# A change to a kernel

A Trainium2 kernel in Tile. Each change is traced through the code before it is run; then its result is given, and at the end why.

## The inputs

From the reference program:

~~~python
D_MODEL = 1024
BATCH = 1
SEQ = 1024
DEPTH = 1
HEAD_DIM = D_MODEL // 16
ATTN_HEADS = 6
ATTN_WIDTH = ATTN_HEADS * HEAD_DIM
ATTN_PATTERNS = ((128, 1), (512, 4), (2048, 16))
HEADS_PER_PATTERN = ATTN_HEADS // len(ATTN_PATTERNS)
CONV_GROUPS = 4
CONV_WIDTH = CONV_GROUPS * HEAD_DIM
CONV_TAPS = 31
LRU_HEADS = 6
LRU_WIDTH = LRU_HEADS * HEAD_DIM
LRU_CONV_TAPS = 4
LRU_C = 8.0
MIX_WIDTH = ATTN_WIDTH + CONV_WIDTH + LRU_WIDTH
D_FF = 4 * D_MODEL
RMS_EPS = 1e-6
LN_EPS = 1e-5
Q0 = 0
K0 = Q0 + ATTN_WIDTH
V0 = K0 + ATTN_WIDTH
CA0 = V0 + ATTN_WIDTH
CG0 = CA0 + CONV_WIDTH
LG0 = CG0 + CONV_WIDTH
LX0 = LG0 + LRU_WIDTH
IN_COLS = LX0 + LRU_WIDTH
DEPTH_2 = 2
N_META = 16
POOL_WIDTH = D_MODEL // 2
POOL_WINDOWS = (2, 4, 8, 16)
POOL_GROUPS = len(POOL_WINDOWS)
POOL_GROUP_DIM = POOL_WIDTH // POOL_GROUPS
N_HEADS = 8
QK_NOPE_DIM = 64
QK_ROPE_DIM = 32
QK_HEAD_DIM = QK_NOPE_DIM + QK_ROPE_DIM
V_HEAD_DIM = 64
MLA_WIDTH = N_HEADS * V_HEAD_DIM
KV_LORA_RANK = 256
def setup_inputs(seed=0):
    out = dict(first_inputs(seed))
    for name, value in second_inputs(seed + 1).items():
        if name != "x":
            out[name + "_2"] = value
    return out
def setup_inputs(seed=0):
    import zlib
    import numpy as np
    out = dict(_drawn_inputs(seed))
    spreads = {}
    factors = {'norm1_g': 5.015,
     'conv_dw_b': 4.877,
     'conv_ln_g': 7.251,
     'conv_ln_b': 8.0,
     'lru_ba': 8.0,
     'lru_bx': 8.0,
     'norm2_g': 3.235,
     'final_g': 2.85,
     'meta_tokens_2': 4.621,
     'norm_gain_2': 8.0,
     'pool_scale_2': 8.0,
     'q_a_norm_gain_2': 8.0,
     'kv_a_norm_gain_2': 8.0,
     'w_q_b_2': 2.707,
     'q_norm_gain_2': 8.0,
     'k_norm_gain_2': 8.0}
    for name, (base, spread) in spreads.items():
        noise = np.random.default_rng([zlib.crc32(name.encode()), seed]).standard_normal(out[name].shape)
        drawn = base * np.exp(spread * noise) if base else spread * noise
        out[name] = __import__('jax').numpy.asarray(drawn.astype(out[name].dtype))
    for name, factor in factors.items():
        out[name] = (out[name] * factor).astype(out[name].dtype)
    return out
~~~

## The kernel

This version passes the check below. Parts that the changes do not touch are left out, as marked.

~~~python
import math
from types import SimpleNamespace
from contextlib import ExitStack
import numpy as np
import concourse.bass as bass
import concourse.tile as tile
from concourse import mybir
from concourse._compat import with_exitstack
F32 = mybir.dt.float32
F32R = mybir.dt.float32r
BF = mybir.dt.bfloat16
I32 = mybir.dt.int32
AF = mybir.ActivationFunctionType
OP = mybir.AluOpType
AX = mybir.AxisListType.X
P = 128
S = 1024
# ... lines 18 to 28 left out
COLS = [("n1", 8), ("n2", 8), ("fg", 8), ("ng0", 8), ("ng1", 8),
        ("cw", 62), ("cb", 2), ("lng", 2), ("lnb", 2),
        ("lw", 12), ("lb", 3), ("ba", 3), ("bx", 3), ("lam", 3),
# ... lines 32 to 40 left out
def f(t):
    return t.bitcast(F32)
class B:
    def __init__(self, ctx, tc, ins, out, debug=None):
        self.tc = tc
        self.nc = tc.nc
        self.i = ins
        self.out = out
        self.debug = debug
        E = ctx.enter_context
        self.cp = E(tc.tile_pool(name="cst", bufs=1))
        self.wp = E(tc.tile_pool(name="w", bufs=3))
        self.up = E(tc.tile_pool(name="u", bufs=NU))
        self.sp = E(tc.tile_pool(name="s", bufs=NS))
        self.ddp = E(tc.tile_pool(name="d", bufs=ND))
        self.tp = E(tc.tile_pool(name="t", bufs=2))
        self.pp = E(tc.tile_pool(name="ps", bufs=5, space=bass.MemoryType.PSUM))
        self.dp = E(tc.tile_pool(name="dr", bufs=1, space=bass.MemoryType.DRAM))
        self.n = 0
        self.bg = []
        self.rate = 0
        self.woff = WOF0
# ... lines 63 to 66 left out
    def u(self, name, shape=(P, L2), dt=F32):
        return self.up.tile(list(shape), dt, name=self.nm(name), tag="u")
    def ur(self, name, shape=(P, L2)):
        return self.u(name, shape, F32R)
    def s(self, name, shape=(P, 512), dt=F32):
        return self.sp.tile(list(shape), dt, name=self.nm(name), tag="s")
    def sr(self, name, shape=(P, 512)):
        return self.s(name, shape, F32R)
    def c(self, name, shape, dt=F32):
        return self.cp.tile(list(shape), dt, name=name)
    def tiny(self, name, shape=(P, 16), dt=F32):
        n = int(np.prod(shape[1:]))
        tag, bufs = ("t16", 16) if n <= 16 else (("t88", 6) if n <= 88 else ("t225", 1))
        return self.tp.tile(list(shape), dt, name=self.nm(name), tag=tag, bufs=bufs)
    def vt(self, name, shape=(P, NT2, 65), dt=F32R):
        return self.up.tile(list(shape), dt, name=self.nm(name), tag="v", bufs=4)
    def mmb(self, name="mm", shape=(P, 512)):
        return self.pp.tile(list(shape), F32, name=self.nm(name), tag="mm", bufs=NMM)
    def axb(self, name="ax", shape=(P, 512)):
        return self.pp.tile(list(shape), F32, name=self.nm(name), tag="ax", bufs=8 - NMM)
    def col(self, name, j=0):
        return self.cols[:, COFF[name] + j:COFF[name] + j + 1]
    def w(self, src, width=1024, hi_eng=None):
        nc = self.nc
        with self.tc.high_priority(offset=self.woff):
            raw = self.wp.tile([P, width], F32, name=self.nm("wr"), tag="wr", bufs=2, padded_shape=[P, 1024]) if False else \
                self.wp.tile([P, 1024], F32, name=self.nm("wr"), tag="wr", bufs=NWR)
            nc.sync.dma_start(raw[:, :width], src)
            hi = self.wp.tile([P, 1024], F32R, name=self.nm("wh"), tag="wh", bufs=NWH)
            lo = self.wp.tile([P, 1024], F32R, name=self.nm("wl"), tag="wl", bufs=NWH)
            nc.scalar.activation(hi[:, :width], raw[:, :width], AF.Copy)
            self.loe.tensor_tensor(lo[:, :width], raw[:, :width], f(hi[:, :width]), op=OP.subtract)
        return hi, lo
    def mm3(self, ps, terms, first=True, last=True):
        nc = self.nc
        n = len(terms)
        for q, (wh, wl, xh, xl) in enumerate(terms):
# ... lines 104 to 106 left out
    def projm(self, wh, wl, wk, xh, xl, chunks):
        pss = []
        for c0, n in chunks:
# ... lines 110 to 112 left out
            pss.append(ps)
        return pss
    def proj(self, wh, wl, wk, xh, xl, chunks, evac):
        for ci, (c0, n) in enumerate(chunks):
# ... lines 117 to 120 left out
            self.pump(self.rate)
    def projkm(self, wh, wl, wk, xh, xl, chunks):
        pss = [self.mmb() for _ in chunks]
# ... lines 124 to 129 left out
    def projk(self, wh, wl, wk, xh, xl, chunks, evac):
        pss = self.projkm(wh, wl, wk, xh, xl, chunks)
        for ci, (ps, (c0, n)) in enumerate(zip(pss, chunks)):
            evac(ci, c0, n, ps[:, :n])
    def pump(self, n):
        wait = []
        while n > 0 and len(wait) < len(self.bg):
            g = next(g for g in self.bg if g not in wait)
            v = next(g, 0)
            if v == 0:
                self.bg.remove(g)
            elif v == YD:
                wait.append(g)
            else:
                n -= v or 1
    def flush(self, k=0):
        while len(self.bg) > k:
            for _ in self.bg.pop(0):
                pass
    def gsplit(self, hi, lo, src, gcol):
        nc = self.nc
        nc.scalar.activation(hi, src, AF.Copy, scale=gcol)
        nc.vector.scalar_tensor_tensor(lo, src, gcol, f(hi), op0=OP.mult, op1=OP.subtract)
    def rsqrt(self, y, x, n, name):
# ... lines 154 to 158 left out
        for _ in range(3):
# ... lines 160 to 190 left out
            tt(e, e, q, op=OP.mult)
            ts(e, e, 1.0 / j, None, op0=OP.add)
        tt(e, e, r, op=OP.mult)
        ts(z, lam, -1.0, 0.0, op0=OP.mult, op1=OP.max)
        stt(out, e, 2.0, z, op0=OP.mult, op1=OP.add)
# ... lines 196 to 204 stand in the diff
            self.nc.vector.tensor_copy(t[:tiles[-1][1], len(tiles) - 1:len(tiles)], ps[:tiles[-1][1], len(tiles) - 1:len(tiles)])
        self.nc.vector.tensor_copy(t[:, :8], ps[:, :8])
        return t
    def bcast(self, dst, colt, tiles, pin=False):
        nc = self.nc
        g = 4
        for b in range(0, len(tiles), g):
# ... lines 212 to 214 left out
            for q, (c0, n) in enumerate(part):
                ins = nc.tensor.transpose(ps[:, c0 - base:c0 - base + n],
                                          colt[:n, b + q:b + q + 1].to_broadcast([n, P]), self.ident[:n, :n])
                if pin and b + q == 0:
                    self.tc.keep_in_program_order(ins)
            wd = part[-1][0] + part[-1][1] - base
            nc.scalar.activation(dst[:, base:base + wd], ps[:, :wd], AF.Copy)
    def consts(self):
# ... lines 223 to 225 left out
        self.ones = self.c("ones", (P, 1))
        nc.vector.memset(self.ones, 1.0)
        warm = self.c("warm", (P, 1))
        nc.scalar.activation(warm, self.ones, AF.Copy)
# ... lines 230 to 242 left out
    def shift_rows(self):
# ... lines 244 to 247 left out
        nc.scalar.activation(self.selr, self_f, AF.Copy)
# ... lines 249 to 253 left out
        nc.scalar.activation(qh, qp, AF.Copy)
# ... lines 255 to 258 left out
    T1 = [(128 * j, 128) for j in range(8)]
    T2 = [(128 * j, 128) for j in range(8)] + [(1024, 16)]
    def block1(self):
        nc, tc = self.nc, self.tc
        col = self.col
        with ExitStack() as c1:
            self.c1p = c1.enter_context(tc.tile_pool(name="c1", bufs=1, reuse_waits="tile"))
            self._block1()
    def _block1(self):
        nc, tc = self.nc, self.tc
        col = self.col
        xh, xl = [], []
        acc = self.u("acc")
        wk = lambda k: slice(128 * k, 128 * k + 128)
        win = self.i["w_in"]
        pss = [self.mmb() for _ in range(4)]
        w0 = []
        def wload(m, parts):
            raw = self.wp.tile([P, 1024], F32, name=self.nm("wr"), tag="wr", bufs=NWR)
            hi = self.wp.tile([P, 1024], F32R, name=self.nm("wh"), tag="wh", bufs=NWH)
            lo = self.wp.tile([P, 1024], F32R, name=self.nm("wl"), tag="wl", bufs=NWH)
            w0.append((hi, lo))
            wd = 1024 // parts
            for q in range(parts):
# ... lines 283 to 285 left out
                nc.scalar.activation(hi[:, c], raw[:, c], AF.Copy)
                nc.vector.tensor_tensor(lo[:, c], raw[:, c], f(hi[:, c]), op=OP.subtract)
                yield 2
        def xload(k, parts):
            x = self.u("x")
            h, l = self.ur("xh"), self.ur("xl")
            xh.append(h)
            xl.append(l)
# ... lines 294 to 297 left out
            for c0, n in CH1:
                self.gsplit(h[:, c0:c0 + n], l[:, c0:c0 + n], x[:, c0:c0 + n], col("n1", k))
            yield 2
            if k == 0:
                nc.scalar.activation(acc[:, :S], x[:, :S], AF.Square)
            else:
                q = self.u("sq")
                nc.scalar.activation(q[:, :S], x[:, :S], AF.Square)
                self.last_x = nc.vector.tensor_tensor(acc[:, :S], acc[:, :S], q[:, :S], op=OP.add)
# ... lines 307 to 309 left out
        gx0, gw0 = xload(0, 2), wload(11, WP0)
        next(gx0)
        for _ in gw0:
            pass
# ... lines 314 to 316 left out
        for _ in wload(9, 2):
            pass
        for g in (gx0, gx1):
            for _ in g:
                pass
# ... lines 322 to 329 left out
        for k in range(2, 8):
            for _ in xload(k, 1):
                pass
# ... lines 333 to 339 left out
        cs = self.colsum(acc, self.T1)
        st = self.tiny("st")
        nc.vector.tensor_scalar(st[:, :8], cs[:, :8], 1.0 / D, 1e-6, op0=OP.mult, op1=OP.add)
# ... lines 343 to 347 left out
        self.bcast(zs, inv, self.T1, pin=True)
# ... lines 349 to 351 left out
        uc = [self.u("uc") for _ in range(2)]
        for ct in range(2):
            sg = self.u("sg")
            def ev_g(ci, c0, n, ps, sg=sg):
                scaled(sg[:, c0:c0 + n], ps, c0, n)
                nc.scalar.activation(sg[:, c0:c0 + n], sg[:, c0:c0 + n], AF.Sigmoid)
            def ev_a(ci, c0, n, ps, ct=ct, sg=sg):
                scaled(uc[ct][:, c0:c0 + n], ps, c0, n)
                self.last_uc = nc.vector.tensor_tensor(uc[ct][:, c0:c0 + n], uc[ct][:, c0:c0 + n], sg[:, c0:c0 + n], op=OP.mult)
            if ct == 0:
# ... lines 362 to 366 left out
                self.proj(wh, wl, wk, xh, xl, CH1[1:], ev_g)
                wh, wl = wpre[1]
                self.proj(wh, wl, wk, xh, xl, CH1, ev_a)
        self.woff = WOFF
        self.loe = nc.vector
# ... lines 372 to 379 stand in the diff
                                               op0=OP.mult, op1=OP.add)
                yield 1.3
        self.rate = 0
        self.bg.append(conv_bg(0))
        self.bg.append(conv_bg(1))
        self.rate = RATE1 * 0.1
        sp = self.tiny("sp")
        lam = self.cols[:, COFF["lam"]:COFF["lam"] + 3]
        with tc.issue_after(self.last_x.ins):
            self.softplus_neg(sp[:, 0:3], lam, 3)
            nc.vector.tensor_scalar(sp[:, 8:11], sp[:, 0:3], 4.0, None, op0=OP.mult)
            nc.vector.tensor_scalar(sp[:, 12:15], sp[:, 0:3], -8.0, None, op0=OP.mult)
# ... lines 392 to 401 stand in the diff
            yield YD
            self.bcast(mub, st, self.T1, pin=PIN)
            yield 1.2
            q0, q1 = self.u("q"), self.u("q")
            for ct, q in ((0, q0), (1, q1)):
# ... lines 407 to 415 stand in the diff
            yield 1.2
            self.rsqrt(inv[:, :8], st[:, :8], 8, "r")
            rb = self.u("rb")
            yield YD
            self.bcast(rb, inv, self.T1, pin=PIN)
            yield 1.2
            for ct in range(2):
                a = cv[ct]
# ... lines 424 to 443 stand in the diff
                ins = nc.tensor.matmul(pa, gw[:, 128 * i:128 * i + 128], uu[:, c0:c0 + n], start=True, stop=True)
                if c0 == 0 and PIN:
                    tc.keep_in_program_order(ins)
                nc.scalar.activation(r[:, c0:c0 + n], pa, AF.Sigmoid, bias=col("ba", i))
# ... lines 448 to 456 stand in the diff
            yield 1.1
            yield YD
            nc.vector.scalar_tensor_tensor(th[:, :S], a[:, :S], 1.0, th[:, :S], op0=OP.add, op1=OP.mult)
            yield 1.3
            nc.vector.tensor_tensor(ig[:, :S], ig[:, :S], th[:, :S], op=OP.mult)
            yield 1.1
            nc.vector.tensor_tensor_scan(uu[:, :S], a[:, :S], ig[:, :S], 0.0, op0=OP.mult, op1=OP.add)
            yield 2.4
            gl = lg[i]
            nc.scalar.activation(r[:, :S], gl[:, :S], AF.Square)
            yield YD
            nc.vector.scalar_tensor_tensor(r[:, :S], r[:, :S], 1.0 / 0.044715, gl[:, :S], op0=OP.add, op1=OP.mult)
            nc.scalar.activation(r[:, :S], r[:, :S], AF.Sigmoid, scale=2.0 * math.sqrt(2.0 / math.pi) * 0.044715)
            nc.vector.tensor_tensor(gl[:, :S], gl[:, :S], uu[:, :S], op=OP.mult)
            yield 2.4
            yield YD
            nc.vector.tensor_tensor(gl[:, :S], gl[:, :S], r[:, :S], op=OP.mult)
# ... lines 474 to 479 stand in the diff
                t = self.u(kind)
                lst.append(t)
# ... lines 482 to 488 stand in the diff
        ghi = {}
        def mix_in(k):
            t = self.d("mx")
            nc.sync.dma_start(t[:, :S], mixd[k])
            h, l = self.ur("mh"), self.ur("ml")
# ... lines 494 to 496 left out
        def wa_gen():
            for m in range(8):
# ... lines 499 to 501 left out
                X2.append(x)
                wh, wl = self.w(self.i["w_out_a"][m], 640)
                for c in CH1:
                    def ev(ci, c0, n, ps, x=x, xs=xs):
                        nc.vector.tensor_tensor(x[:, c0:c0 + n], ps, xs[:, c0:c0 + n], op=OP.add)
                    self.proj(wh, wl, wk, [ghi[k][0] for k in (5, 6, 7, 3, 4)], [ghi[k][1] for k in (5, 6, 7, 3, 4)], [c], ev)
                    yield 1
# ... lines 509 to 517 stand in the diff
            if stp == (1, 1, 0):
                mix_in(3)
                mix_in(4)
            if stp[0] == 2:
                next(wa)
        self.attn1(xh, xl, wk, win, scaled, hook)
        self.attn1_end(ghi, wa)
        for _ in wa:
            pass
        xh, xl = [], []
        acc = self.u("acc")
        for m in range(8):
# ... lines 530 to 538 left out
            for c0, n in CH1:
                self.gsplit(h[:, c0:c0 + n], l[:, c0:c0 + n], x[:, c0:c0 + n], col("n2", m))
            xh.append(h)
            xl.append(l)
            if m == 0:
                nc.scalar.activation(acc[:, :S], x[:, :S], AF.Square)
            else:
                q = self.u("sq")
                nc.scalar.activation(q[:, :S], x[:, :S], AF.Square)
                nc.vector.tensor_tensor(acc[:, :S], acc[:, :S], q[:, :S], op=OP.add)
        NB = 32 // KB
        MU = 8 // KB
        fft = {}
        def up(b, j, pss=None):
            if pss is None:
                wh, wl = self.w(self.i["w_up"][b * KB + j])
# ... lines 555 to 567 left out
            else:
                for ci, (c0, n) in enumerate(CH1):
                    ev(ci, c0, n, pss[ci])
        def tail(bs):
            ks = [(b, j) for b in bs for j in range(KB)]
# ... lines 573 to 579 left out
        def down(b):
            for m in range(8):
                if m % MU == 0:
                    wh, wl = self.w(self.i["w_down"][b * KB + m // MU])
                off = (m % MU) * 128 * KB
# ... lines 585 to 587 left out
                self.proj(wh, wl, lambda k: slice(off + 128 * k, off + 128 * k + 128),
                          [fft[b, j][0] for j in range(KB)], [fft[b, j][1] for j in range(KB)], CH1, ev)
        first = []
        for j in range(2):
            wh, wl = self.w(self.i["w_up"][j])
            first.append((self.projm if j else self.projkm)(wh, wl, wk, xh, xl, CH1))
        cs = self.colsum(acc, self.T1)
        st = self.tiny("st")
        nc.vector.tensor_scalar(st[:, :8], cs[:, :8], 1.0 / D, 1e-6, op0=OP.mult, op1=OP.add)
        inv = self.tiny("inv")
        self.rsqrt(inv[:, :8], st[:, :8], 8, "r")
        self.bcast(zs, inv, self.T1)
        for j in range(KB):
            up(0, j, first[j] if j < 2 else None)
        self.b2_prep()
        for b in range(NB - 3):
            up(b + 1, 0)
            down(b)
            for j in range(1, KB):
                up(b + 1, j)
        for b in (NB - 2, NB - 1):
            for j in range(KB):
# ... lines 610 to 612 left out
    def attn1(self, xh, xl, wk, win, scaled, hook):
        nc, tc = self.nc, self.tc
        col = self.col
        bmf = [self.u("bm", (P, 1024)) for _ in range(2)]
        bm = self.c1p.tile([P, 6, 256], BF, name="bm")
        nc.sync.dma_start(bmf[0][:, :768], self.i["cst"][:, 256:256 + 768])
# ... lines 619 to 625 stand in the diff
        nc.sync.dma_start(e2f, self.i["e2"])
        nc.vector.tensor_copy(e2, e2f)
        QH, QL, KH, KL, VH, VL = {}, {}, {}, {}, {}, {}
        MX = {}
        Mts = []
        def mxg(g, d):
            mx = self.tiny("mx", (P, 16))
            yield YD
            for j in range(2):
                R = slice(64 * j, 64 * j + 64)
                per = 2 if g < 2 else 4
                W = 256 if g < 2 else 128
                for b in range(0, 8, per):
# ... lines 639 to 641 left out
                    for a in range(per):
# ... lines 643 to 646 left out
                        nc.tensor.matmul(pw[:, a, o0:W], QH[g][R, 128 * tq:128 * tq + 128], KH[g][R, ks:128 * tq + 128],
                                         start=True, stop=False)
                        nc.tensor.matmul(pw[:, a, o0:W], idb, bm[:, 2 * g + j, 256 - (W - o0):256],
# ... lines 650 to 657 left out
            yield YD
# ... lines 659 to 661 left out
            nc.scalar.activation(mt, ps[:, :P], AF.Copy)
# ... lines 663 to 666 left out
            if g == 0:
                Mts.append(mr)
# ... lines 669 to 673 left out
        def shg():
            Mt = Mts[0]
            yield 0.1
            for g, (wnd, d) in enumerate(PATTERNS):
                nc.scalar.activation(sha[32 * g:32 * g + 2, :].rearrange("p (r l) -> p r l", r=d),
                                     Mt.rearrange("p (l r) -> p r l", r=d), AF.Copy, scale=-1.0)
        def chained():
            while mgs:
                yield from mgs.pop(0)
        chain = None
        for kind, g in [("q", 0), ("k", 0), ("q", 1), ("k", 1), ("q", 2), ("k", 2), ("v", 0), ("v", 1), ("v", 2)]:
            d = PATTERNS[g][1]
            if True:
# ... lines 687 to 695 left out
                if kind != "v":
                    h, l = self.ur(kind + "h"), self.ur(kind + "l")
                    for c0 in (0, 512):
                        nc.scalar.activation(h[:, c0:c0 + 512], t[:, c0:c0 + 512], AF.Copy)
                        nc.vector.tensor_tensor(l[:, c0:c0 + 512], t[:, c0:c0 + 512], f(h[:, c0:c0 + 512]), op=OP.subtract)
                    (QH if kind == "q" else KH)[g] = h
                    (QL if kind == "q" else KL)[g] = l
                else:
# ... lines 704 to 706 left out
                    for b in range(2):
# ... lines 708 to 711 left out
                        nc.scalar.activation(h[:, 4 * b:4 * b + 4, :, 0:64], pvw, AF.Copy)
                        nc.vector.tensor_tensor(l[:, 4 * b:4 * b + 4, :, 0:64], pvw, f(h[:, 4 * b:4 * b + 4, :, 0:64]), op=OP.subtract)
                    VH[g], VL[g] = h, l
                if kind == "k":
                    mg = mxg(g, d)
                    mgs.append(mg)
                    if g == 2:
                        mgs.append(shg())
                    if chain is None or chain not in self.bg:
                        chain = chained()
                        self.bg.insert(0, chain)
        for _ in chain:
            pass
        if chain in self.bg:
            self.bg.remove(chain)
# ... lines 727 to 734 left out
        for j in range(2):
            QZ.append((self.d("qzh", (P, S), F32R), self.d("qzl", (P, S), F32R)))
            for t in QZ[j]:
                nc.gpsimd.memset(f(t[64 - 64 * j:128 - 64 * j, :]), 0.0)
        steps = [(g, j, b) for g in range(3) for j in range(2) for b in range(0, 8, 2 if g < 2 else 4)]
        state = {}
        def s_part(g, j, b):
            R = slice(64 * j, 64 * j + 64)
# ... lines 743 to 750 stand in the diff
            if per == 2:
                pw = ps.rearrange("p (o a w) -> p a o w", o=2, a=2)
            else:
                pw = ps.rearrange("p (a o w) -> p a o w", o=1, a=4)
            for a in range(per):
# ... lines 756 to 762 left out
                nc.tensor.matmul(out, KH[g][:, ksl], qv(qzh), start=True, stop=False)
                nc.tensor.matmul(out, KH[g][:, ksl], qv(qzl), start=False, stop=False)
                nc.tensor.matmul(out, KL[g][:, ksl], qv(qzh), start=False, stop=False)
# ... lines 766 to 771 left out
            if per == 2:
                wd = 256 + 128 * sum(nx)
                assert nx in ([True, True], [True, False])
                nc.scalar.activation(p[:, 0:256], ps[:, 0:256], AF.Exp, scale=0.125, bias=col("bo", 2 * g + j))
                nc.scalar.activation(p[:, 256:wd], ps[:, 256:wd], AF.Exp, scale=0.125, bias=col("bp", 2 * g + j))
            else:
                nc.scalar.activation(p, ps, AF.Exp, scale=0.125, bias=col("bo", 2 * g + j))
# ... lines 779 to 781 left out
        def o_part(stp, sp):
            g, j, b = stp
            ph, pl, nx, per = sp
            d = PATTERNS[g][1]
            R = slice(64 * j, 64 * j + 64)
            if b == 0:
                if j == 0:
                    self.yatt.append(self.u("ya"))
                state["ob"] = [self.mmb("ob") for _ in range(2)]
# ... lines 791 to 795 left out
            for a in range(per):
# ... lines 797 to 802 left out
                for (qt, o0, nq) in runs:
                    oo = ob[qt // 4][0:65, 128 * (qt % 4):128 * (qt % 4) + 128 * nq].rearrange("p (o w) -> p o w", o=nq)
                    hh = pvw(ph)[:, a, o0:o0 + nq, :]
                    ll = pvw(pl)[:, a, o0:o0 + nq, :]
                    nc.tensor.matmul(oo, vh, hh, start=False, stop=False)
                    nc.tensor.matmul(oo, vh, ll, start=False, stop=False)
                    nc.tensor.matmul(oo, vl, hh, start=False, stop=(kt % 4 == 3 and qt == kt and o0 + nq == 1))
            for c in range(2):
# ... lines 811 to 814 left out
                if d == 1:
                    yv = y[R, 512 * c:512 * c + 512]
                    lv = lrow[32 * j:32 * j + 1, 512 * c:512 * c + 512]
                    ov, olv = o[0:64, :], o[64:65, :]
                else:
                    yv = y[R, :S].rearrange("p (l r) -> p r l", r=d)[:, rr * c:rr * c + rr, :]
# ... lines 821 to 823 left out
                nc.scalar.activation(yv, ov, AF.Copy)
# ... lines 825 to 829 left out
        for stp in steps:
            pend.append((stp, s_part(*stp)))
            if len(pend) > LAG1:
                o_part(*pend.pop(0))
            hook(stp)
        for t in pend:
            o_part(*t)
    def attn1_end(self, ghi, wa):
# ... lines 838 to 850 left out
        for _ in range(NWA):
            next(wa)
        hl = [(self.ur("mh"), self.ur("ml")) for _ in range(3)]
        for c0, n in CH1:
            ps = self.axb("rb")
            self.tc.keep_in_program_order(nc.tensor.matmul(ps, self.e2, rh[:, c0:c0 + n], start=True, stop=True))
            for g in range(3):
# ... lines 858 to 860 left out
                nc.scalar.activation(h[:, c0:c0 + n], y[:, c0:c0 + n], AF.Copy)
# ... lines 862 to 870 left out
    def d(self, name, shape=(P, L2), dt=F32):
        return self.ddp.tile(list(shape), dt, name=self.nm(name), tag="d")
    def b2_prep(self):
        nc = self.nc
        col = self.col
# ... lines 876 to 893 left out
        ts(ang, ang, float(NM), col("invf"), op0=OP.add, op1=OP.mult)
# ... lines 895 to 906 left out
        ts(k, k, col("sgn"), None, op0=OP.mult)
# ... lines 908 to 918 left out
    def b2_first(self, m, x):
        nc = self.nc
        col = self.col
        h, l = self.ur("xh"), self.ur("xl")
        for c0, n in CH1:
            self.gsplit(h[:, NM + c0:NM + c0 + n], l[:, NM + c0:NM + c0 + n], x[:, c0:c0 + n], self.fgng[:, m:m + 1])
        self.gsplit(h[:, 0:NM], l[:, 0:NM], self.meta[:, m, :], col("ng0", m))
        self.xg[0].append(h)
        self.xg[1].append(l)
        if m == 0:
            self.acc1, self.acc2 = self.u("acc1"), self.u("acc2")
            q1, q2 = self.acc1, self.acc2
            nc.gpsimd.memset(q1[:, :NM], 0.0)
        else:
            q1, q2 = self.u("sq1"), self.u("sq2")
        nc.scalar.activation(q1[:, NM:], x[:, :S], AF.Square)
        nc.scalar.activation(q2[:, NM:], x[:, :S], AF.Square, scale=col("fg", m))
        nc.scalar.activation(q2[:, :NM], self.meta[:, m, :], AF.Square)
        if m:
            nc.vector.tensor_tensor(self.acc1[:, NM:], self.acc1[:, NM:], q1[:, NM:], op=OP.add)
            nc.vector.tensor_tensor(self.acc2, self.acc2, q2, op=OP.add)
    def b2_hres(self, X2):
        nc = self.nc
        col = self.col
        cs1 = self.colsum(self.acc1, self.T2)
# ... lines 944 to 948 left out
        cs2 = self.colsum(self.acc2, self.T2)
# ... lines 950 to 960 left out
        def hres_bg():
            for m in range(8):
                t = self.d("hr")
                nc.vector.tensor_copy(t[:, :NM], self.meta[:, m, :])
                nc.vector.scalar_tensor_tensor(t[:, NM:], X2[m][:, :S], col("fg", m), i1b[:, NM:], op0=OP.mult, op1=OP.mult)
                nc.sync.dma_start(self.hd[0][m], t)
                yield 1
        self.bg.append(hres_bg())
        self.rate = 1
    def layer(self, l):
        nc = self.nc
        col = self.col
# ... lines 973 to 980 left out
        def scale_cols(accsum, n, name):
            zc = self.zc
            cs = self.colsum(accsum, T2)
            v = self.tiny("v")
            nc.vector.tensor_tensor(v[:, :9], zc[:, :9], zc[:, :9], op=OP.mult)
            nc.vector.scalar_tensor_tensor(v[:, :9], cs[:, :9], 1.0 / n, v[:, :9], op0=OP.mult, op1=OP.mult)
# ... lines 987 to 991 left out
        def lat(m0, cnt, gname, name, n, CC=CHF):
            hs, ls = [], []
            acc = self.u("acc")
            if CC[0][0]:
                nc.gpsimd.memset(acc[:, :CC[0][0]], 1.0)
            for m in range(cnt):
                wh, wl = self.w(win[m0 + m])
                h, lo = self.ur(name + "h"), self.ur(name + "l")
                def ev(ci, c0, nn, ps):
                    self.gsplit(h[:, c0:c0 + nn], lo[:, c0:c0 + nn], ps, col(gname, m))
                    if m == 0:
                        nc.scalar.activation(acc[:, c0:c0 + nn], ps, AF.Square)
                    else:
                        q = self.s("sq")
                        nc.scalar.activation(q[:, :nn], ps, AF.Square)
                        nc.vector.tensor_tensor(acc[:, c0:c0 + nn], acc[:, c0:c0 + nn], q[:, :nn], op=OP.add)
# ... lines 1008 to 1019 left out
        def rope(t, cs, q0=0):
# ... lines 1021 to 1033 left out
        wh, wl = self.w(win[2])
# ... lines 1035 to 1076 left out
        wh, wl = self.w(self.i[f"wk_{l}"])
# ... lines 1078 to 1111 left out
        wh, wl = self.w(self.i[f"wv_{l}"])
        for j, (c0, n) in enumerate(T2):
# ... lines 1114 to 1135 left out
        th, tl, mp = [], [], {}
# ... lines 1137 to 1186 left out
        cs = trig()
# ... lines 1188 to 1229 left out
        self.rate = RATE2
# ... lines 1231 to 1237 left out
        for g in (3, 2, 1, 0):
            wh, wl = self.w(win[9 + g])
            uu = self.u("up")
# ... lines 1241 to 1262 left out
        self.rate = 0
        for _ in att.run():
            pass
        for _ in self.om_pair(l, 3):
# ... lines 1267 to 1269 left out
        late = []
# ... lines 1271 to 1291 left out
        if not last:
            acc = self.u("acc")
# ... lines 1294 to 1314 left out
        if not last:
            def chain():
                cs = self.colsum(acc, T2)
# ... lines 1318 to 1324 left out
    def rlgrp(self, l, h0, h1):
# ... lines 1326 to 1328 left out
        R = slice(16 * h0, 16 * h1)
        rl = self.tiny("rl", (P, 65))
        nc.vector.reciprocal(rl[R, :nl], self.lcol[R, :nl])
        rlh = self.tiny("rlh", (P, 65), F32R)
        rll = self.tiny("rll", (P, 65), F32R)
        nc.vector.tensor_copy(rlh[R, :nl], rl[R, :nl])
        nc.vector.tensor_tensor(rll[R, :nl], rl[R, :nl], f(rlh[R, :nl]), op=OP.subtract)
# ... lines 1336 to 1339 left out
    def om_pair(self, l, m):
# ... lines 1341 to 1349 left out
        self.oh.append(h)
        self.ol.append(lo)
        prev = None
        for c0, n in CM:
            ps = self.mmb("rb")
            nc.tensor.matmul(ps[:, :n], self.ep[:, m, :], self.rh[:, c0:c0 + n], start=True, stop=True)
            nc.vector.tensor_tensor(o[:, c0:c0 + n], ps[:, :n], o[:, c0:c0 + n], op=OP.mult)
            nc.scalar.activation(h[:, c0:c0 + n], o[:, c0:c0 + n], AF.Copy)
# ... lines 1358 to 1362 left out
    def attn2(self, l, fr, fill):
# ... lines 1364 to 1375 left out
        def prep(hd):
# ... lines 1377 to 1393 left out
            for src, h, lo, e, CC in ((kf, kh, kl, hd, CHF), (qf, qh, ql, 8 + hd, CQ)):
                for c0, n in CC:
                    ps = self.mmb("fp")
                    R = src.shape[0]
                    nc.tensor.matmul(ps[0:R, :n], self.esel[:, e, 0:R], fr[:, c0:c0 + n], start=True, stop=True)
                    nc.vector.tensor_tensor(src[:, c0:c0 + n], ps[0:R, :n], src[:, c0:c0 + n], op=OP.mult)
                    nc.scalar.activation(h[0:R, c0:c0 + n], src[:, c0:c0 + n], AF.Copy)
                    nc.vector.tensor_tensor(lo[:, c0:c0 + n], src[0:96, c0:c0 + n], f(h[0:96, c0:c0 + n]), op=OP.subtract)
                    yield
            for p_, j in ((P, slice(0, 8)), (NM, slice(8, 9))):
                nc.scalar.activation(vh[:p_, j, 0:64], vf[:p_, j, :], AF.Copy)
# ... lines 1405 to 1407 left out
            for i, (q0, n) in enumerate(QT):
                ke = q0 + n
                for ci, k0 in enumerate(range(0, ke, 512)):
                    k1 = min(ke, k0 + 512)
                    ps = self.mmb("mx")
                    dg = max(k0, q0)
                    has = dg < k1
                    nc.tensor.matmul(ps[:n, :k1 - k0], qh[0:96, q0:q0 + n], kh[0:96, k0:k1], start=True, stop=True)
                    if has:
                        z0 = 512 + k0 - q0
# ... lines 1418 to 1431 left out
            nc.scalar.activation(mt[:nq, :], ps[:nq, :P], AF.Copy)
# ... lines 1433 to 1437 left out
        for hd in range(8):
            for c0, n in CQ:
                js = [j for j in range(NT2) if 128 * j < c0 + n]
                for j in js:
                    steps.append((hd, c0, n, j, j == js[-1]))
        per = len(steps) // 8
        nmx = sum((q0 + n + 511) // 512 for q0, n in QT)
        state = {}
        def s_part(hd, c0, n, j, lastj):
# ... lines 1447 to 1458 left out
            def evac():
# ... lines 1460 to 1463 left out
                nc.scalar.activation(p[:kn, :w], st[:kn, :w], AF.Exp, scale=SC)
                state["i"] = i = state.get("i", -1) + 1
                if i % PHD < PHA:
                    nc.scalar.activation(ph[:kn, :w], p[:kn, :w], AF.Copy)
# ... lines 1468 to 1472 left out
        def o_part(step, sp):
            hd, c0, n, j, lastj = step
            ph, pl, kn, s0, w = sp
# ... lines 1476 to 1487 left out
            def post():
                if not lastj:
                    return
                nc.scalar.activation(osb[:, c0:c0 + n], ob[0:65, :n], AF.Copy)
# ... lines 1492 to 1501 left out
        def run():
# ... lines 1503 to 1509 left out
            for i, stp in enumerate(steps):
                hd, q = stp[0], i % per
                if q == 0:
                    if gen is not None:
                        for _ in gen:
                            pass
                    gen = prep(hd + 1) if hd < 7 else None
                    used = 0
                    cost = [0.1 * FPC] * (len(CHF) + len(CQ)) + [1] * (nmx + 4)
                    total = sum(cost)
                sm, evac, w = s_part(*stp)
                om, post = o_part(*pend.pop(0)) if len(pend) >= LAG else ([], None)
                for x in sm:
                    x()
                pend.append((stp, evac()))
                goal = (units - keep) * (i + 1) // len(steps)
                while done < min(units, goal - FSP // 2):
# ... lines 1527 to 1532 left out
                if hd == 6 and q == RLQ:
                    self.rlgrp(l, 0, 6)
                if hd == 7 and q == OMQ:
                    omg = (x for j in range(3) for x in self.om_pair(l, j))
                if hd == 7 and q >= OMQ:
                    next(omg, 0)
                want = total * max(0, q + 1 - PSL) // (per - PTL)
                while gen is not None and used < want:
                    used += cost.pop(0) if cost else 1
                    if next(gen, 0) == 0:
                        gen = None
                while done < min(units, goal):
                    done += 1
                    next(fill, 0)
            for _ in omg:
                pass
# ... lines 1549 to 1568 left out
    def b2_consts(self):
        nc = self.nc
        self.bo = self.c2p.tile(list((P, 7, 9)), F32R, name="bo")
# ... lines 1572 to 1574 left out
        self.esel = self.c2p.tile(list((89, 16, 97)), F32R, name="esel")
# ... lines 1576 to 1579 left out
        nc.sync.dma_start(ef[:, :776], self.i["esel"][:, 776:1552])
        nc.vector.tensor_copy(self.esel[:, 8:16, :], ef[:, :776].rearrange("p (a b) -> p a b", a=8))
        self.mz = self.c2p.tile([P, 640], BF, name="mz")
        nc.gpsimd.memset(self.mz[:, 0:512], 0.0)
        nc.vector.tensor_copy(self.mz[:, 512:640], self.mk[:, 1, :])
        self.ep = self.c2p.tile(list((72, 4, P)), F32R, name="ep")
# ... lines 1586 to 1592 stand in the diff
    a = np.arange(128)
    cst = np.zeros((128, 256 + 1536), np.float32)
    cst[:, 0:128] = np.eye(128)
    sw = (a // 32) * 32 + (a % 32 + 16) % 32
    cst[sw, 128 + a] = 1.0
# ... lines 1598 to 1600 left out
    for g, (_, d) in enumerate(PATTERNS):
# ... lines 1602 to 1646 left out
    ic = np.ones((4, 16), np.float32)
# ... lines 1648 to 1652 left out
    return dict(bo=bo.reshape(128, 63), esel=esel.reshape(89, 1552), ep=ep.reshape(72, 512), icnt=icnt, cst=cst, qp=qp, sel1=sel1, e2=e2, mask=mask.reshape(128, 384))
def _layout(x):
# ... lines 1655 to 1661 left out
    wd = x["w_down"][0].reshape(32 // KB, KB, 128, KB, 8 // KB, 128)
    A["w_down"] = np.ascontiguousarray(wd.transpose(0, 3, 2, 4, 1, 5)).reshape(32, 128, 1024)
    A["w_tail"] = _tiles(x["w_down"][0][26 * 128:], 8, 6)
    lw = np.zeros((128, 768), np.float32)
    for q, nm in enumerate(("lru_wa", "lru_wx")):
        for h in range(6):
            i, r = h // 2, 64 * (h % 2)
            lw[r:r + 64, 384 * q + 128 * i + r:384 * q + 128 * i + r + 64] = x[nm][0, h]
    A["lru_w"] = lw
# ... lines 1671 to 1677 left out
    put("cw", x["conv_dw_w"][0])
    put("cb", x["conv_dw_b"][0])
    put("lng", x["conv_ln_g"][0])
    put("lnb", x["conv_ln_b"][0])
    put("lw", x["lru_conv_w"][0])
    put("lb", x["lru_conv_b"][0])
# ... lines 1684 to 1702 left out
    A["onerow"] = np.ones((1, L2), np.float32)
    A["pos"] = np.concatenate([np.arange(NM, dtype=np.int32) - NM, x["positions_2"][0].astype(np.int32)])[None]
    A["metaT"] = np.ascontiguousarray(x["meta_tokens_2"].T.reshape(8, 128, NM).transpose(1, 0, 2)).reshape(128, 8 * NM)
    for l in range(2):
# ... lines 1707 to 1717 left out
        for nm, key in (("pu", "pool_w_up_2"), ("mu", "mla_w_up_2")):
            t = _tiles(x[key][l], 8, 4).reshape(4, 2, 128, 512)
            A[f"{nm}_{l}"] = np.ascontiguousarray(t.transpose(0, 2, 1, 3)).reshape(4, 128, 1024)
# ... lines 1721 to 1723 left out
globals().update(_PARAMS)
# ... lines 1725 to 1749 left out
~~~

## The check

Each version is built for the chip and then run in the instruction-level simulator with its race detector on. The run must end, and the outputs must be finite and agree with the reference within bounds. A version can fail by a data race, a semaphore race, a deadlock, NaN or inf, wrong values, a read of memory that it has not written, or a refusal by the build. The simulator fills memory that was never written with NaN and refuses most reads of bytes that still belong to an earlier tile. Tile gives a tile its slot at its first write; tiles of one tag take their slots in the order in which the code first writes them, while other ready work may be reordered; a deadlock over slots is found when the kernel is built.

## Change 1, to the kernel above

~~~diff
--- before.py
+++ after.py
@@ -196,9 +196,12 @@
     def colsum(self, acc, tiles, nrows=P, pin=False):
         ps = self.axb("cs")
         for j, (c0, n) in enumerate(tiles):
-            ins = self.nc.tensor.matmul(ps[:n, j:j + 1], acc[:nrows, c0:c0 + n], self.ones[:nrows, :], start=True, stop=True)
-            if pin and j == 0:
-                self.tc.keep_in_program_order(ins)
+            accs = acc if isinstance(acc, list) else [acc]
+            for q, ac in enumerate(accs):
+                ins = self.nc.tensor.matmul(ps[:n, j:j + 1], ac[:nrows, c0:c0 + n], self.ones[:nrows, :],
+                                            start=q == 0, stop=q == len(accs) - 1)
+                if pin and j == 0 and q == 0:
+                    self.tc.keep_in_program_order(ins)
         t = self.tiny("csb")
         if tiles[-1][1] < P:
             self.nc.gpsimd.memset(t, 1.0)
@@ -372,8 +375,8 @@
         cv = [self.u("cv") for _ in range(2)]
         def conv_bg(ct):
             a = cv[ct]
-            nc.vector.tensor_scalar(a[:, :S], uc[ct][:, :S], col("cw", 2 * 30 + ct), col("cb", ct), op0=OP.mult, op1=OP.add)
-            yield 0.7
+            nc.scalar.activation(a[:, :S], uc[ct][:, :S], AF.Identity, scale=col("cw", 2 * 30 + ct), bias=col("cb", ct))
+            yield 0.1
             for t in range(29, -1, -1):
                 sh = 30 - t
                 nc.vector.scalar_tensor_tensor(a[:, sh:S], uc[ct][:, :S - sh], col("cw", 2 * t + ct), a[:, sh:S],
@@ -392,10 +395,8 @@
         gw = self.c1p.tile([P, 768], F32, name="gw")
         nc.sync.dma_start(gw, self.i["lru_w"])
         def ln_bg():
-            sm = self.u("sm")
-            nc.vector.tensor_tensor(sm[:, :S], cv[0][:, :S], cv[1][:, :S], op=OP.add)
             yield YD
-            cs = self.colsum(sm, self.T1, pin=PIN)
+            cs = self.colsum([cv[0], cv[1]], self.T1, pin=PIN)
             st = self.tiny("st")
             nc.vector.tensor_scalar(st[:, :8], cs[:, :8], 1.0 / 256, None, op0=OP.mult)
             mub = self.u("mub")
@@ -407,9 +408,8 @@
                 nc.vector.tensor_tensor(cv[ct][:, :S], cv[ct][:, :S], mub[:, :S], op=OP.subtract)
                 nc.scalar.activation(q[:, :S], cv[ct][:, :S], AF.Square)
                 yield 1.2
-            nc.vector.tensor_tensor(q0[:, :S], q0[:, :S], q1[:, :S], op=OP.add)
             yield YD
-            cs = self.colsum(q0, self.T1, pin=PIN)
+            cs = self.colsum([q0, q1], self.T1, pin=PIN)
             st = self.tiny("st")
             nc.vector.tensor_scalar(st[:, :8], cs[:, :8], 1.0 / 256, 1e-5, op0=OP.mult, op1=OP.add)
             inv = self.tiny("inv")
@@ -424,20 +424,22 @@
                 nc.vector.tensor_tensor(a[:, :S], a[:, :S], rb[:, :S], op=OP.mult)
                 sg = self.u("sg")
                 nc.scalar.activation(sg[:, :S], a[:, :S], AF.Sigmoid, scale=col("lng", ct), bias=col("lnb", ct))
-                nc.vector.tensor_scalar(a[:, :S], a[:, :S], col("lng", ct), col("lnb", ct), op0=OP.mult, op1=OP.add)
+                nc.scalar.activation(a[:, :S], a[:, :S], AF.Identity, scale=col("lng", ct), bias=col("lnb", ct))
                 nc.vector.tensor_tensor(a[:, :S], a[:, :S], sg[:, :S], op=OP.mult)
                 nc.sync.dma_start(mixd[3 + ct], a[:, :S])
                 yield 1.2
         def lru_bg(i):
             uu = self.u("uu")
-            nc.vector.tensor_scalar(uu[:, :S], lx[i][:, :S], col("lw", 9 + i), col("lb", i), op0=OP.mult, op1=OP.add)
-            yield 1.2
+            nc.scalar.activation(uu[:, :S], lx[i][:, :S], AF.Identity, scale=col("lw", 9 + i), bias=col("lb", i))
+            yield 0.2
             for t in range(2, -1, -1):
                 sh = 3 - t
                 nc.vector.scalar_tensor_tensor(uu[:, sh:S], lx[i][:, :S - sh], col("lw", 3 * t + i), uu[:, sh:S],
                                                op0=OP.mult, op1=OP.add)
                 yield 1.2
-            r, ig = self.u("r"), self.u("ig")
+            lt = self.u if self.late else self.d
+            self.held.append(i)
+            r, ig, a = lt("r"), lt("ig"), lt("a")
             yield YD
             for c0, n in CH1:
                 pa = self.axb()
@@ -448,9 +450,9 @@
                 pb = self.axb()
                 nc.tensor.matmul(pb, gw[:, 384 + 128 * i:384 + 128 * i + 128], uu[:, c0:c0 + n], start=True, stop=True)
                 nc.scalar.activation(ig[:, c0:c0 + n], pb, AF.Sigmoid, bias=col("bx", i))
-            a, th = self.u("a"), self.u("th")
+            th = r
+            nc.scalar.activation(a[:, :S], r[:, :S], AF.Exp, scale=sp[:, 12 + i:13 + i])
             nc.scalar.activation(th[:, :S], r[:, :S], AF.Tanh, scale=sp[:, 8 + i:9 + i])
-            nc.scalar.activation(a[:, :S], r[:, :S], AF.Exp, scale=sp[:, 12 + i:13 + i])
             nc.scalar.activation(th[:, :S], th[:, :S], AF.Sqrt)
             yield YD
             nc.vector.tensor_tensor(ig[:, :S], ig[:, :S], uu[:, :S], op=OP.mult)
@@ -474,6 +476,8 @@
             nc.sync.dma_start(mixd[5 + i], gl[:, :S])
             yield 1.1
         lx, lg = [], []
+        self.late, self.held = False, []
+        lrus = []
         for i in range(3):
             for kind, lst, m0 in (("lx", lx, 16), ("lg", lg, 13)):
                 wh, wl = self.w(win[m0 + i])
@@ -482,7 +486,8 @@
                 def ev(ci, c0, n, ps, t=t):
                     scaled(t[:, c0:c0 + n], ps, c0, n)
                 self.proj(wh, wl, wk, xh, xl, CH1, ev)
-            self.bg.append(lru_bg(i))
+            lrus.append(lru_bg(i))
+            self.bg.append(lrus[i])
             if i == 0:
                 self.bg.append(ln_bg())
         X2 = []
@@ -509,9 +514,15 @@
         wa = wa_gen()
         def hook(stp):
             if stp == (0, 0, 0):
+                self.rate = 0
+                self.late = True
+                while self.bg and (self.bg[0] not in lrus or lrus.index(self.bg[0]) in self.held):
+                    for _ in self.bg.pop(0):
+                        pass
+            if stp[0] == 0:
+                self.pump(LRA)
+            if stp == (1, 0, 0):
                 self.flush()
-                self.rate = 0
-            if stp == (1, 0, 0):
                 mix_in(5)
                 mix_in(6)
                 mix_in(7)
@@ -619,7 +630,7 @@
         nc.sync.dma_start(bmf[1][:, :768], self.i["cst"][:, 256 + 768:256 + 1536])
         idb = self.idb
         for hh in range(2):
-            nc.vector.tensor_copy(bm[:, 3 * hh:3 * hh + 3, :], bmf[hh][:, :768].rearrange("p (a b) -> p a b", a=3))
+            nc.scalar.activation(bm[:, 3 * hh:3 * hh + 3, :], bmf[hh][:, :768].rearrange("p (a b) -> p a b", a=3), AF.Copy)
         selr, sha = self.selr, self.sha
         e2 = self.c1p.tile([97, P], F32R, name="e2")
         e2f = self.s("e2f", (97, P))
@@ -743,8 +754,8 @@
             sel = selr[:, 128 * (2 * g + j):128 * (2 * g + j) + 128]
             qzh, qzl = QZ[j]
             if b == 0:
-                nc.vector.tensor_copy(qzh[R, :], QH[g][R, :S])
-                nc.vector.tensor_copy(qzl[R, :], QL[g][R, :S])
+                nc.scalar.activation(qzh[R, :], f(QH[g][R, :S]), AF.Copy)
+                nc.scalar.activation(qzl[R, :], f(QL[g][R, :S]), AF.Copy)
             per = 2 if g < 2 else 4
             ps = self.axb("st")
             nx = [self.has_next(g, b + a) for a in range(per)]
@@ -1586,7 +1597,7 @@
         ef = self.u("ef", (72, 512))
         nc.sync.dma_start(ef, self.i["ep"])
         nc.vector.tensor_copy(self.ep, ef.rearrange("p (a b) -> p a b", a=4))
-_PARAMS = dict(PHD=5, PHA=4, LAG1=2, RATE1=60, LAG=3, KB=2, RATE2=5, FPC=5, PTL=2, PSL=0, HS2=3, HSD=1, OMQ=3, FSP=2, WP0=4, NWA=3, PIN=1, YD=999, WOF0=20, YLP=0, RLQ=10, NU=30, NS=10, ND=6, NMM=5, WOFF=150, NWR=2, NWH=2)
+_PARAMS = dict(PHD=5, PHA=4, LAG1=2, RATE1=44, LRA=4, LAG=3, KB=2, RATE2=5, FPC=5, PTL=2, PSL=0, HS2=3, HSD=1, OMQ=3, FSP=2, WP0=4, NWA=3, PIN=1, YD=999, WOF0=20, YLP=0, RLQ=10, NU=30, NS=10, ND=6, NMM=5, WOFF=150, NWR=2, NWH=2)
 def _tiles(w, mt, kt, mw=128):
     return np.ascontiguousarray(w.reshape(kt, 128, mt, mw).transpose(2, 1, 0, 3)).reshape(mt, 128, kt * mw)
 def _consts():
~~~

### Trace

1. Hunks, in diff order.
 - `colsum`: accepts a list; each column j of one "ax" bank becomes a group over the list. `start` only at q==0, pin only at j==0, q==0.
 - `conv_bg`: first tap moves from VectorE to ScalarE `Identity`; yield 0.1.
 - `ln_bg`: "u" tile `sm` and the add into `q0` go; `colsum` gets `[cv[0], cv[1]]` and `[q0, q1]`.
 - `ln_bg` tail: affine becomes an in-place `Identity`.
 - `lru_bg`: first tap on ScalarE; `r, ig, a` from tag "d" (6 slots) unless `self.late`; `held` records i; `th = r`; Exp precedes Tanh.
 - lx/lg loop: `late`, `held`, `lrus`. Hook: partial drain at (0,0,0), `pump(LRA)` for g==0, `flush` at (1,0,0).
 - `bm`, `qzh`, `qzl` copies go to ScalarE.
 - `RATE1` 60 to 44, `LRA=4`.

2. `colsum`, first trips: j=0 issues cv[0] with start, then cv[1] with start=False, stop=True, both to `ps[:128, 0:1]`; j=1 repeats at column 1; j=7 is last. Could j=1's start clear the bits of column 0 before its second term lands? The Trainium skill's PSUM page says a first matmul clears bits of the whole bank by quadrant, not data. In code order column 0 is complete when column 1 starts, so losing its bit is harmless. The order must not be swapped, although cv[1] may be ready later than cv[0]. Two TensorE instructions on one bank within a tensor keep queue order, and matmuls complete in program order, so the second term of column j stays ahead of the start of j+1. A plain array gives `accs=[acc]`, with start and stop both true, as before.

3. Are both summands written before `colsum` reads them? `self.bg` holds conv 0, conv 1, lru 0, ln, lru 1, lru 2. `pump` picks the first generator not in `wait`; the convs yield no YD, so neither is ever skipped. ln is reached only after both ended. Its first `next` stops at `yield YD` with nothing issued; the next reads finished cv tiles. The later subtract into cv[ct] is a tracked write after read. `q1` is written in the loop over `((0, q0), (1, q1))` before the second `colsum`. The sum is over 256 channels in either form.

4. `Identity` writes. `scale=col(...)`, `bias=col(...)` are [128,1] pointer operands in SBUF, legal for ScalarE, and out = scale*in+bias is the old mult-add, with one rounding instead of possibly two. `a[:, :S]` in the tail is read by the Sigmoid and then overwritten in place on the same engine, then multiplied by `sg`: the same chain as before. For conv, taps `a[:, sh:S]` follow within columns 0..1023, which were all initialised. Values stay.

5. `th = r`. Old: th=Tanh(r), a=Exp(r). New: `a` takes Exp(r) first, then r is overwritten by Tanh(r) and Sqrt. The swap of the two lines is what keeps Exp's input intact. `th` is read in (a+1)*th, which rewrites it in place, and in `ig*th`; under the name r the tile is next written at `nc.scalar.activation(r[:, :S], gl[:, :S], AF.Square)`, after both. A write after read between VectorE and ScalarE, which Tile tracks.

6. Slots of tag "d". `r, ig, a` are 3 per instance, so lru 0 and lru 1 fill 6; QZ needs 4 more, and its memsets are traced before the hook drains the lrus. Does the build find a cycle? Run the pump: 4.4 per call, conv yields of 1.3. Pump 1 takes 5 conv yields, pumps 2 to 7 four each, pump 8 five including the 0.1; pumps 9 to 12 take conv 1 to 19 of 31. If each q/k projection pumps twice (its lines are left out), pumps 13 to 15 finish conv 1, and pump 16 runs lru 0 through 0.2+3*1.2 to `held` and YD, plus part of lru 1. Pump 17 writes r, ig, a of lru 0 and makes lru 1 held.

7. After the gate step, what does an lru with written tiles still need? VectorE and ScalarE work on `ig, th, a, uu, gl`, and a DMA out. No matmul, no PSUM, no new "d" tile. So even when traced after QZ's memset and after `s_part(0,0,0)`, that work is ready on its own and may be reordered ahead; it frees the 6 slots and QZ gets 4. A third instance written before QZ simply waits for lru 0's three. No cycle there.

8. The dangerous state is held but not yet written when QZ is traced: QZ 4 + r + ig = 6, and `a` would need a seventh slot, with QZ alive until the last attention step and `mix_in` behind it. It arises only if an instance meets its first YD in the very last pump before attention, since the next pump writes all three tiles in one go. By step 6's count, without chain costs, lru 2 reaches YD about pump 20 and is written at 21; q2 and k2 pumps continue to 24. Costs of `mxg` are in lines left out, so the exact last pump is not derivable. An instance not yet at `lt` when `late = True` takes "u" slots instead, which is the line that covers the general case.

9. Hook loop at (0,0,0): `self.bg[0] not in lrus` drains ln; `in held` drains lrus with "d" tiles; it stops at the first unheld. An unheld lru ahead of a held one cannot occur, because `pump` passes an lru only when it sits at a YD, that is, already held. Leftovers get pump(4) eight times for g=0, then `flush` at (1,0,0) precedes `mix_in(5)`, so `mixd` is written in program order before its load. At that point QZ holds 4 and `mx` two, as before the change.

10. ScalarE copies. `bm` is BF in SBUF from an F32 view [128,3,256]: the same cast. `qzh[R]` from `f(QH[g][R, :S])`: partitions 64j on both sides, an already rounded F32R value copied again. The other half is zeroed by `memset(f(t[64 - 64 * j:128 - 64 * j, :]))`, disjoint. `late` and `held` are set before any lru generator runs.

11. Weighing. No certain fault follows. The riskiest new access is the "d" allocation against QZ: written instances close by step 7, late ones by `lt = self.u if self.late else self.d`, leaving only the narrow state of step 8. Wrong values through PSUM bits are closed by same-bank queue order. The forecast is a pass, with a slot deadlock as the likeliest alternative.

Verdict before the run: it passes the check (chance of passing: 76 in 100).

### Result

The version deadlocked.

~~~text
DeadlockException: Deadlock detected!
Tile vh1820_11870 (needed by I-11872, InstMemset from kernel.py::1403) is waiting for a slot of tag 'v' of pool 'u' (bufs=4); all of that tag's slots are held by vh1577_10556, vh1695_11325, vl1578_10557, vl1696_11326.
Tile FR2989_17837 (needed by I-17838, InstMemset from kernel.py::1100) is waiting for a slot of tag 't225' of pool 't' (bufs=1); all of that tag's slots are held by FR1290_8556.
Tile wh256_1899 (needed by I-1901, InstActivation from kernel.py::97) is waiting for a slot of tag 'wh' of pool 'w' (bufs=2); all of that tag's slots are held by wh228_1682, wh243_1806.
Tile mm233_1716 (needed by I-1717, InstMatmult from kernel.py::104) is waiting for a slot of tag 'mm' of pool 'ps' (bufs=5); all of that tag's slots are held by mm189_1409, mm197_1475, mm214_1584, mm224_1645, mm231_1687.
Tile wr384_2603 (needed by I-2604, InstDMACopy from kernel.py::94) is waiting for a slot of tag 'wr' of pool 'w' (bufs=2); all of that tag's slots are held by wr255_1897, wr366_2477.
Tile q175_1372 (needed by I-1376, InstActivation from kernel.py::409) is waiting for a slot of tag 'u' of pool 'u' (bufs=30); all of that tag's slots are held by cv70_502, cv71_503, kf168_1307, kh132_1120, kl133_1121, lg107_901, mr172_1338, q174_1371, qh119_1040, qh163_1295, ql120_1041, ql164_1296, sha56_355, uu151_1202, xh13_122, xh20_155, xh24_166, xh28_177, xh32_188, xh36_199, xh40_210, xh7_98, xl14_123, xl21_156, xl25_167, xl29_178, xl33_189, xl37_200, xl41_211, xl8_99.
If the tiles on a line above must be live at the same time, raise bufs= for their tag or give some of them another tag.
  line 1752, in kernel: with tile.TileContext(nc) as tc:
~~~

## Trying a fix

The "u" line shows the root: `q175`, the second square in `ln_bg`, needs slot 31. Holders: 16 xh/xl, six q/k halves, `kf168`, `sha56`, `mr172`, two cv, `q174`, `uu151`, `lg107`. `RATE1=44` gives 4.4 per pump, so conv 1 ends only at pump 16; `uu151` (lru 2) comes at pump 17 and `q174`, `q175` at pump 20, after `kf168`. The name numbers fit that count. The lru 2 gate, which would free `uu151` and `lg107`, is traced after the second `colsum`, which reads `q175`; its "ax" tiles are first written after those of the `rb` broadcast, which needs that colsum's result. Kf168 needs later `kh`, `kl`. The cycle closes. Moving only q0, q1 to "d" leaves `kl` at 31. A repair must place the gates before that colsum and before k1: the earlier rate does.

~~~diff
--- before.py
+++ after.py
@@ -1598,5 +1598,5 @@
         nc.sync.dma_start(ef, self.i["ep"])
         nc.vector.tensor_copy(self.ep, ef.rearrange("p (a b) -> p a b", a=4))
-_PARAMS = dict(PHD=5, PHA=4, LAG1=2, RATE1=44, LRA=4, LAG=3, KB=2, RATE2=5, FPC=5, PTL=2, PSL=0, HS2=3, HSD=1, OMQ=3, FSP=2, WP0=4, NWA=3, PIN=1, YD=999, WOF0=20, YLP=0, RLQ=10, NU=30, NS=10, ND=6, NMM=5, WOFF=150, NWR=2, NWH=2)
+_PARAMS = dict(PHD=5, PHA=4, LAG1=2, RATE1=60, LRA=4, LAG=3, KB=2, RATE2=5, FPC=5, PTL=2, PSL=0, HS2=3, HSD=1, OMQ=3, FSP=2, WP0=4, NWA=3, PIN=1, YD=999, WOF0=20, YLP=0, RLQ=10, NU=30, NS=10, ND=6, NMM=5, WOFF=150, NWR=2, NWH=2)
 def _tiles(w, mt, kt, mw=128):
     return np.ascontiguousarray(w.reshape(kt, 128, mt, mw).transpose(2, 1, 0, 3)).reshape(mt, 128, kt * mw)
~~~

At 6 per pump both convs are traced by pump 12, q0 and q1 at pump 15, lru 1 and lru 2 gates in that same pump, and the second colsum at pump 16. The gates no longer stand behind it, so uu and lg slots return before k1. Lru 2 waits in "d" only for lru 0, which needs no further slot. The "u" peak near pump 15 is about 30, and left-out lines may hide a later cycle; passing is likely. Chance of passing: 82 in 100.

The patched version passed the check.

The run confirms that 60 removes the wait; it was not run on a chip. It cures the fault for the check and gives up the slower pumping, leaving `LRA` in place. The pump numbers guess at left-out lines. "A repair must place the gates" is too strict: the build's message also names more slots for the tag, or another tag for some of its tiles. More slots were not run here. "leaves `kl` at 31" is a count, not a shown deadlock.

## Why change 1 failed

The rule that decides comes from the check's description: tiles of one tag are first written in the order of the code. A tile that finds its tag full therefore holds back every later tile of that tag, even one whose own work would soon free a slot. The same two `q` lines stand in the passing kernel; its rate of 60 placed them earlier, before the later key tiles.

On a chip. The build stops while the instructions are being ordered, so no program exists and nothing reaches a chip.

The trace in hindsight. No step counted tag "u". Step 3 visited `q1` only for values, and steps 6 to 8 put the whole slot question on "d", for which the message lists no wait. Step 1 noted that `sm` goes and that `r, ig, a` move to "d", but no step asked whether the "u" tiles that remain still fit at a later `ln_bg`.

Step 6 followed the pumps for the lrus only. It did not carry `ln_bg`, which stands between lru 0 and lru 1 in `self.bg`, on to the pumps where it writes `mub`, `q0` and `q1`, by then beside more q/k tiles. Step 8's feared state, held but unwritten "d" tiles beside QZ, is not what the run showed. Its claim that the next pump always writes the three tiles is also false: `pump` stops when its count `n` is spent, and generators earlier in `self.bg` can spend it before that instance is resumed. Step 11 named a slot deadlock as the alternative, in the wrong tag.

To carry over. When a change to pump rates or flush points moves a background generator later, recount every tag it still allocates from against the tiles live at its new place, in first-write order. Fewer tiles in that generator do not by themselves show that it fits.
